# A change to a kernel

A Trainium2 kernel in Tile. Each change is traced through the code before it is run; then its result is given, and at the end why.

## The inputs

From the reference program:

~~~python
D_MODEL = 1024
BATCH = 1
SEQ = 1024
DEPTH = 2
SC_GROUPS = 8
SC_WIDTH = 512
SC_WIDTH_CONV = 3
CF_GROUPS = 8
CF_WIDTH = 512
CF_WIDTH_CONV = 31
EV_IN = 3 * SC_WIDTH + 2 * CF_WIDTH
EV_OUT_IN = SC_WIDTH + CF_WIDTH
LRU_HEADS = 8
LRU_WIDTH = 512
LRU_BLOCK = LRU_WIDTH // LRU_HEADS
LRU_CONV = 4
LRU_C = 8.0
DIL_PATTERNS = ((128, 1), (512, 4), (2048, 16))
N_DIL_GROUPS = len(DIL_PATTERNS)
DIL_HEADS = 4
DIL_HEAD_DIM = 64
DIL_OUT = DIL_HEADS * DIL_HEAD_DIM
DIL_QKV = N_DIL_GROUPS * DIL_OUT
ATTN_BLOCK = 128
OD_IN = 2 * LRU_WIDTH + 3 * DIL_QKV
OD_OUT_IN = LRU_WIDTH + DIL_OUT
D_FF = 2816
FFN_CONV = 3
N_EVEN = (DEPTH + 1) // 2
N_ODD = DEPTH // 2
EPS = 1e-6
kernel_name = "hybrid_conv_lru_dilated_trunk"
_drawn_inputs = setup_inputs
def setup_inputs(seed: int = 0) -> dict:
    key = jax.random.key(seed)
    ks = iter(jax.random.split(key, 40))
    f32 = jnp.float32
    def nrm(shape, fan_in):
        return jax.random.normal(next(ks), shape, f32) * (fan_in ** -0.5)
    def gain(shape):
        return 1.0 + 0.05 * jax.random.normal(next(ks), shape, f32)
    def bias(shape):
        return 0.01 * jax.random.normal(next(ks), shape, f32)
    u = jax.random.uniform(next(ks), (N_ODD, LRU_WIDTH), f32, minval=0.9, maxval=0.999)
    a0 = u ** (1.0 / LRU_C)
    lam = jnp.log(a0) - jnp.log1p(-a0)
    return {
        "x": jax.random.normal(next(ks), (BATCH, SEQ, D_MODEL), f32),
        "mix_norm_g": gain((DEPTH, D_MODEL)),
        "ffn_norm_g": gain((DEPTH, D_MODEL)),
        "ev_w_in": nrm((N_EVEN, D_MODEL, EV_IN), D_MODEL),
        "ev_sc_conv_w": nrm((N_EVEN, SC_WIDTH_CONV, SC_WIDTH), SC_WIDTH_CONV),
        "ev_cf_conv_w": nrm((N_EVEN, CF_WIDTH_CONV, CF_WIDTH), CF_WIDTH_CONV),
        "ev_cf_conv_b": bias((N_EVEN, CF_WIDTH)),
        "ev_cf_ln_g": gain((N_EVEN, CF_WIDTH)),
        "ev_cf_ln_b": bias((N_EVEN, CF_WIDTH)),
        "ev_w_out": nrm((N_EVEN, EV_OUT_IN, D_MODEL), EV_OUT_IN),
        "od_w_in": nrm((N_ODD, D_MODEL, OD_IN), D_MODEL),
        "od_lru_conv_w": nrm((N_ODD, LRU_CONV, LRU_WIDTH), LRU_CONV),
        "od_lru_conv_b": bias((N_ODD, LRU_WIDTH)),
        "od_lru_wa": nrm((N_ODD, LRU_HEADS, LRU_BLOCK, LRU_BLOCK), LRU_BLOCK),
        "od_lru_ba": bias((N_ODD, LRU_WIDTH)),
        "od_lru_wx": nrm((N_ODD, LRU_HEADS, LRU_BLOCK, LRU_BLOCK), LRU_BLOCK),
        "od_lru_bx": bias((N_ODD, LRU_WIDTH)),
        "od_lru_lam": lam,
        "od_q_norm_g": gain((N_ODD, DIL_HEAD_DIM)),
        "od_k_norm_g": gain((N_ODD, DIL_HEAD_DIM)),
        "od_w_out": nrm((N_ODD, OD_OUT_IN, D_MODEL), OD_OUT_IN),
        "ffn_w_gate": nrm((DEPTH, D_MODEL, D_FF), D_MODEL),
        "ffn_w_up": nrm((DEPTH, D_MODEL, D_FF), D_MODEL),
        "ffn_conv_w": nrm((DEPTH, FFN_CONV, D_FF), FFN_CONV),
        "ffn_conv_b": bias((DEPTH, D_FF)),
        "ffn_w_down": nrm((DEPTH, D_FF, D_MODEL), D_FF),
    }
def setup_inputs(seed=0):
    import zlib
    import numpy as np
    out = dict(_drawn_inputs(seed))
    spreads = {}
    factors = {'ev_cf_conv_b': 4.472,
     'ev_cf_ln_b': 8.0,
     'od_lru_conv_b': 2.811,
     'od_lru_ba': 64.0,
     'od_lru_bx': 55.104,
     'od_q_norm_g': 8.0,
     'od_k_norm_g': 8.0,
     'ffn_conv_b': 8.0}
    for name, (base, spread) in spreads.items():
        noise = np.random.default_rng([zlib.crc32(name.encode()), seed]).standard_normal(out[name].shape)
        drawn = base * np.exp(spread * noise) if base else spread * noise
        out[name] = __import__('jax').numpy.asarray(drawn.astype(out[name].dtype))
    for name, factor in factors.items():
        out[name] = (out[name] * factor).astype(out[name].dtype)
    return out
~~~

## The kernel

This version passes the check below. Parts that the changes do not touch are left out, as marked.

~~~python
import math
from contextlib import ExitStack
import numpy as np
import concourse.bass as bass
import concourse.tile as tile
from concourse import mybir
from concourse._compat import with_exitstack
F32 = mybir.dt.float32
F32R = mybir.dt.float32r
AF = mybir.ActivationFunctionType
ALU = mybir.AluOpType
AX = mybir.AxisListType
P = 128
D = 1024
S = 1024
NT = S // P
KD = D // P
EPS = 1e-6
NEG = -1.0e30
DFF = 2816
NF = DFF // P
DIL = ((128, 1), (512, 4), (2048, 16))
NH = 4
DH = 64
_C = {}
# ... lines 26 to 33 left out
NPAR = _n
U_EVIN, U_EVOUT = 0, 20
U_F = (28, 28 + 66 + 26 + 6)
U_LRU = 28 + 66
U_QKV = U_LRU + 8
U_ODOUT = U_QKV + 18
NU = U_F[1] + 66
@with_exitstack
def trunk(ctx, tc, x, wpk, par, wgate, masks, ident, out):
    nc = tc.nc
    cpool = ctx.enter_context(tc.tile_pool(name="cpool", bufs=1))
    hpool = ctx.enter_context(tc.tile_pool(name="hpool", bufs=8))
    xpool = ctx.enter_context(tc.tile_pool(name="xpool", bufs=2))
    npool = ctx.enter_context(tc.tile_pool(name="npool", bufs=1))
    dpool = ctx.enter_context(tc.tile_pool(name="dpool", bufs=1, space=bass.MemoryType.DRAM))
    uid = [0]
    def nm(s):
        uid[0] += 1
        return f"{s}_{uid[0]}"
    def h_tile():
        return hpool.tile([P, 4, 512], F32R, tag="hT", name=nm("hT"))
    def g_tile(dt=F32):
        return E["g"].tile([P, 1024], dt, tag="g", name=nm("g"))
    def x_tile(a, b):
        return xpool.tile([P, a, b], F32, tag="x", name=nm("x"))
    E = {}
    def e_tile(dt=F32):
        return E["e"].tile([P, 1024], dt, tag="e", name=nm("e"))
    def mm_tile():
        return E["mm"].tile([P, 1024], F32, tag="mm", name=nm("mm"))
    def tr_tile(shape):
        return E["tr"](shape)
    def open_w(st):
        E["w"] = st.enter_context(tc.tile_pool(name=nm("wp"), bufs=8, reuse_waits="tile"))
        E["r"] = st.enter_context(tc.tile_pool(name=nm("rp"), bufs=2, reuse_waits="tile"))
        E["g"] = st.enter_context(tc.tile_pool(name=nm("gp"), bufs=8, reuse_waits="tile"))
    def open_e(st):
        E["e"] = st.enter_context(tc.tile_pool(name=nm("ep"), bufs=7, reuse_waits="tile"))
        E["t"] = lambda: e_tile()[:, 0:512]
    def t_tile():
        return E["t"]()
    def open_ffn(st):
        for key, bufs in (("hx", 6), ("s", 6), ("r2", 2), ("tp", 5)):
            E[key] = st.enter_context(tc.tile_pool(name=nm(key + "p"), bufs=bufs, reuse_waits="tile"))
        E["t"] = lambda: E["tp"].tile([P, 512], F32, tag="tp", name=nm("tp"))
        E["u"] = st.enter_context(
            tc.tile_pool(name=nm("up"), bufs=6, space=bass.MemoryType.PSUM, reuse_waits="tile"))
        open_tr(st, 2)
    def hx_tile():
        return E["hx"].tile([P, 4, 512], F32R, tag="hx", name=nm("hx"))
    def u_tile():
        return E["u"].tile([P, 512], F32, tag="u", name=nm("u"))
    def open_psum(st, mm_bufs, tr_bufs):
        E["mm"] = st.enter_context(
            tc.tile_pool(name=nm("mmp"), bufs=mm_bufs, space=bass.MemoryType.PSUM, reuse_waits="tile"))
        open_tr(st, tr_bufs)
    def open_tr(st, tr_bufs):
        trp = st.enter_context(
            tc.tile_pool(name=nm("trp"), bufs=tr_bufs, space=bass.MemoryType.PSUM, reuse_waits="tile"))
        E["tr"] = lambda shape: trp.tile(shape, F32, tag="tr", name=nm("tr"))
    idt = cpool.tile([P, P], F32, name="idt")
    parm = cpool.tile([P, NPAR], F32, name="parm")
    msk = cpool.tile([P, 3, P], F32, name="msk")
    one1 = cpool.tile([P, P], F32, name="one1")
    nhalf = cpool.tile([P, 8], F32, name="nhalf")
    ecst = cpool.tile([P, 4], F32, name="ecst")
    stw, ste = ExitStack(), ExitStack()
    open_w(stw)
    open_e(ste)
    open_psum(ste, 3, 2)
    raws = {}
    def raw_tile():
        return E["r"].tile([P, 1024], F32, tag="raw", name=nm("raw"))
    def fetch(u):
        raw = raw_tile()
        nc.sync.dma_start(raw, wpk[u])
        return raw
    def w_tile():
        return E["w"].tile([P, 1024], F32R, tag="w", name=nm("w"))
    last_lo = [None]
    def split(raw, alloc, parts=(slice(0, 1024),)):
        hi, lo = alloc(), alloc()
        for p in parts:
            nc.scalar.copy(hi[:, p], raw[:, p])
            last_lo[0] = nc.vector.tensor_sub(lo[:, p], raw[:, p], hi[:, p].bitcast(F32))
        return hi, lo
    def load_w(u, alloc=w_tile):
        raw = raws.pop(u) if u in raws else fetch(u)
        return split(raw, alloc, cuts) if u == U_EVIN else split(raw, alloc)
    xs = [x_tile(KD, 512) for _ in range(2)]
    nc.scalar.dma_start(parm[:, 0:32], par[:, 0:32])
    raw0 = raws[U_EVIN] = raw_tile()
# ... lines 126 to 130 left out
    for i in range(1, 8):
        hf, c = i // 4, slice(2 * (i % 4), 2 * (i % 4) + 2)
        nc.sync.dma_start(xs[hf][:, c, :], x[hf, :, c, :])
        if i == 3:
            raws[U_EVIN + 1] = fetch(U_EVIN + 1)
    nc.sync.dma_start(idt, ident)
    nc.sync.dma_start(parm[:, 32:], par[:, 32:])
    nc.sync.dma_start(msk, masks)
# ... lines 139 to 141 left out
    def pc(name, i=0):
        c = _C[name] + i
        return parm[:, c:c + 1]
    xscr = [dpool.tile([2, P, KD, 512], F32, name=f"xscr{i}") for i in range(3)]
    fscr = [dpool.tile([NF, P, 1024], F32, name=f"fscr{i}") for i in range(2)]
    vscr = dpool.tile([2, S, 256], F32, name="vscr")
    ascr = dpool.tile([2, S, 264], F32, name="ascr")
    class Pair:
        def __init__(self):
            self.t = [[h_tile() for _ in range(2)] for _ in range(2)]
        def hi(self, k):
            return self.t[0][k // 4][:, k % 4, :]
        def lo(self, k):
            return self.t[1][k // 4][:, k % 4, :]
    def mm(o, l, r, st, sp):
        nc.tensor.matmul(o, lhsT=l, rhs=r, start=st, stop=sp)
    def colvec(sm, nt, scale):
        pv = tr_tile([P, nt])
        for T in range(nt):
            mm(pv[:, T:T + 1], sm[:, T * P:(T + 1) * P], one1[:, 0:1], True, True)
        rs = cpool.tile([P, nt], F32, tag=f"rs{nt}", bufs=4, name=nm("rs"))
        nc.vector.tensor_scalar(rs, pv, scale, EPS, ALU.mult, ALU.add)
        nc.gpsimd.tensor_tensor(rs, rs, nhalf[:, :nt], ALU.pow)
        return rs
    def diag(dg, rs, nt):
        for T in range(nt):
            nc.vector.tensor_scalar(dg[:, T * P:(T + 1) * P], idt, rs[:, T:T + 1], None, ALU.mult)
    class Norm:
        def __init__(self, n, xs):
            self.n, self.xs, self.acc, self.rs, self.dg, self.br = n, xs, {}, {}, {}, None
        def gain(self, c):
            return pc("ng", 8 * self.n + c)
        def stat(self, hf, c):
            xk = self.xs[hf][:, c, :]
            if hf not in self.acc:
                self.acc[hf] = npool.tile([P, 512], F32, tag="acc", name=nm("acc"))
                nc.scalar.activation(self.acc[hf], xk, AF.Square)
            else:
                sq = t_tile()
                nc.scalar.activation(sq, xk, AF.Square)
                nc.gpsimd.tensor_add(self.acc[hf], self.acc[hf], sq)
        def prep(self, hf):
            self.rs[hf] = rs = colvec(self.acc[hf], 4, 1.0 / D)
            self.dg[hf] = t_tile()
            diag(self.dg[hf], rs, 4)
        def spread(self, hf):
            ps = tr_tile([P, 512])
            mm(ps, one1, self.dg[hf][:, 0:512], True, True)
            if self.br is None:
                self.br = npool.tile([P, 1024], F32, tag="br", name=nm("br"))
            nc.scalar.copy(self.br[:, hf * 512:(hf + 1) * 512], ps)
        def part(self, hi, lo, src, scale=None):
            if scale is None:
                nc.scalar.copy(hi, src)
                nc.vector.tensor_sub(lo, src, hi.bitcast(F32))
            else:
                nc.scalar.activation(hi, src, AF.Identity, scale=scale)
                nc.vector.scalar_tensor_tensor(lo, src, scale, hi.bitcast(F32), ALU.mult, ALU.subtract)
    class Plain(Norm):
        def __init__(self, n, xs):
            super().__init__(n, xs)
            self.hT = [Pair(), None]
        def put(self, hf, c):
            if self.hT[hf] is None:
                self.hT[hf] = Pair()
            h = self.hT[hf]
            self.part(h.hi(c), h.lo(c), self.xs[hf][:, c, :], self.gain(c))
    class Fast(Norm):
        def __init__(self, n, xs):
            super().__init__(n, xs)
            self.op = {}
        def tiles(self, name):
            if name not in self.op:
                a = hx_tile if name in ("T1", "T2", "T3") else h_tile
                self.op[name] = (a(), a())
            return self.op[name]
        def split(self, name, k, src, scale=None):
            hi, lo = self.tiles(name)
            self.part(hi[:, k, :], lo[:, k, :], src, scale)
        def put(self, hf, c):
            k, low = c % 4, c < 4
            x0, x1 = self.xs[0], self.xs[hf]
            g = self.gain(c)
            if hf == 0:
                self.split("B11" if low else "B21", k, x0[:, c, :], g)
            elif low:
                t1 = x0[:, k, :]
                nc.vector.tensor_sub(t1, x1[:, k, :], t1)
                nc.scalar.activation(t1, t1, AF.Identity, scale=g)
                self.split("T1", k, t1)
            else:
                t = x0[:, k, :]
                b22 = t_tile()
                nc.scalar.activation(b22, x1[:, c, :], AF.Identity, scale=g)
                nc.vector.tensor_sub(t, b22, t)
                self.split("T2", k, t)
                t3 = x1[:, k, :]
                self.split("B22", k, b22)
                nc.vector.scalar_tensor_tensor(t3, t3, self.gain(k), b22, ALU.mult, ALU.subtract)
                self.split("T3", k, t3)
                t4 = x0[:, c, :]
                nc.vector.scalar_tensor_tensor(t4, t4, g, t, ALU.mult, ALU.subtract)
                self.split("T4", k, t4)
    def in_part(ps, w, hT, hf, hook):
        wh, wl = w
        h = hT[hf]
        o = ps[:, hf * 512:(hf + 1) * 512]
        for k in range(KD):
            hook(k)
            c = slice(k * P, (k + 1) * P)
            mm(o, wh[:, c], h.hi(k), k == 0, False)
            mm(o, wl[:, c], h.hi(k), False, False)
            mm(o, wh[:, c], h.lo(k), False, k == KD - 1)
    def in_full(ps, w, hT):
        wh, wl = w
        for k in range(KD):
            c = slice(k * P, (k + 1) * P)
            for hf in range(2):
                o = ps[:, hf * 512:(hf + 1) * 512]
                mm(o, wh[:, c], hT[hf].hi(k), k == 0, False)
                mm(o, wh[:, c], hT[hf].lo(k), False, False)
            for hf in range(2):
                o = ps[:, hf * 512:(hf + 1) * 512]
                mm(o, wl[:, c], hT[hf].hi(k), False, k == KD - 1)
    def in_first(units, norm, hooks):
        pss, ws = [], []
        for hf in range(2):
            for i, u in enumerate(units):
                if hf == 0:
                    ws.append(load_w(u))
                    pss.append(mm_tile())
                in_part(pss[i], ws[i], norm.hT, hf, lambda k: hooks.get((hf, i, k), lambda: None)())
        return pss
    def in_unit(u, hT):
        w = load_w(u)
        ps = mm_tile()
        in_full(ps, w, hT)
        return ps
    def out_pair(xs, hf, cp, parts):
        ps = mm_tile()
        n = len(parts)
        t = slice(hf * 512, (hf + 1) * 512)
        for i, ((ah, al), (wh, wl)) in enumerate(parts):
            for cc in range(2):
                c = slice((2 * cp + cc) * P, (2 * cp + cc + 1) * P)
                o = ps[:, cc * 512:(cc + 1) * 512]
                mm(o, wh[:, c], ah[:, t], i == 0, False)
                mm(o, wh[:, c], al[:, t], False, False)
                mm(o, wl[:, c], ah[:, t], False, i == n - 1)
        xv = xs[hf][:, 2 * cp:2 * cp + 2, :]
        nc.vector.tensor_add(xv, xv, ps.rearrange("p (a b) -> p a b", a=2))
    def conv_rest(t, src, ws, n):
        for j in range(1, n):
            nc.vector.scalar_tensor_tensor(t[:, j:], src[:, :S - j], ws(n - 1 - j), t[:, j:], ALU.mult, ALU.add)
    def rows4():
        t = [h_tile().rearrange("p (a b) c -> p a (b c)", b=2) for _ in range(2)]
        return [t[j // 2][:, j % 2, :] for j in range(4)]
    def r_tile():
        return g_tile(F32R)
    def spill(xs, n):
        def f(hf, c):
            nc.sync.dma_start(xscr[n][hf, :, c, :], xs[hf][:, c, :])
        return f
    class Weights:
        def __init__(self, u):
            raw = E["r2"].tile([P, 2, 1024], F32, tag="raw", name=nm("raw"))
            nc.sync.dma_start(raw, wpk[u:u + 2].rearrange("u p c -> p u c"))
            self.s = {"A11": raw[:, 0, 0:512], "A12": raw[:, 0, 512:1024],
                      "A21": raw[:, 1, 0:512], "A22": raw[:, 1, 512:1024]}
        SUMS = {"S1": ("A21", "A22", ALU.add), "S2": ("S1", "A11", ALU.subtract),
                "S4": ("A12", "S2", ALU.subtract), "S3": ("A21", "A11", ALU.subtract)}
        def get(self, name):
            if name not in self.s:
                a, b, op = self.SUMS[name]
                self.s[name] = t_tile()
                nc.vector.tensor_tensor(self.s[name], self.s[a], self.s[b], op)
            w = E["s"].tile([P, 2, 512], F32R, tag="s", name=nm("s"))
            nc.scalar.copy(w[:, 0, :], self.s[name])
            nc.vector.tensor_sub(w[:, 1, :], self.s[name], w[:, 0, :].bitcast(F32))
            return w
    def product(bank, w, b, first):
        bh, bl = b
        for k in range(4):
            c = slice(k * P, (k + 1) * P)
            for j, (l, r) in enumerate(((w[:, 0, c], bh), (w[:, 0, c], bl), (w[:, 1, c], bh))):
                nc.tensor.matmul(bank, lhsT=l, rhs=r[:, k, :], start=first and k + j == 0,
                                 stop=k == 3 and j == 2, skip_group_check=True)
    def gate_up(layer, f, norm):
        w, op, br = Weights(U_F[layer] + 2 * f), norm.op, norm.br
        X, Y, Z = u_tile(), u_tile(), u_tile()
        ws = x_tile(4, 1024)
        g, t, a = ws[:, 0, :], ws[:, 1, :], ws[:, 0, :]
        s1, s5, s6 = ws[:, 2, 0:512], ws[:, 2, 512:1024], ws[:, 3, 0:512]
        lo, hi = slice(0, 512), slice(512, 1024)
        product(X, w.get("A11"), op["B11"], True)
        nc.scalar.copy(s1, X)
        yield
        product(Y, w.get("A12"), op["B21"], True)
        nc.vector.tensor_add(g[:, lo], s1, Y)
        yield
        product(Z, w.get("S1"), op["T1"], True)
        nc.scalar.copy(s5, Z)
        yield
        product(X, w.get("S2"), op["T2"], False)
        nc.scalar.copy(s6, X)
        yield
        product(Z, w.get("S4"), op["B22"], False)
        nc.vector.tensor_add(g[:, hi], s6, Z)
        nc.vector.tensor_mul(g, g, norm.br)
        nc.scalar.activation(t, g, AF.Identity, bias=pc(f"fb{layer}", f), scale=pc(f"fw{layer}", 44 + f))
        conv_rest(t, g, lambda i: pc(f"fw{layer}", 22 * i + f), 3)
        nc.scalar.activation(t, t, AF.Silu)
        nc.vector.tensor_mul(t, t, norm.br)
        yield
        product(X, w.get("S3"), op["T3"], False)
        nc.vector.tensor_add(s5, s5, X)
        yield
        product(X, w.get("A22"), op["T4"], False)
        nc.vector.tensor_mul(a[:, lo], t[:, lo], X)
        nc.vector.tensor_mul(a[:, hi], t[:, hi], s5)
        nc.sync.dma_start(fscr[layer][f], a)
        yield
    PASSES = ([(0, c) for c in range(6)], [(0, 6), (0, 7)] + [(1, c) for c in range(4)],
              [(1, c) for c in range(4, 8)])
    def ffn(layer, norm, xin, make, between):
        gen = {f: gate_up(layer, f, norm) for f in range(NF)}
        order = [0, 0, 1, 1, 0, 1, 0, 0, 0, 1, 0, 1, 1]
        for f in range(2, NF):
            order += [f, f - 1] + [f] * 5
        order.append(NF - 1)
        for n, f in enumerate(order):
            next(gen[f])
            if n == 5:
                norm.prep(1)
            elif n == 6:
                norm.spread(1)
        xs, done = {}, None
        for pi, keys in enumerate(PASSES):
            halves = sorted({hf for hf, _ in keys})
            for hf in halves:
                if hf not in xs:
                    xs[hf] = x_tile(KD, 512)
                    for cp in range(4):
                        c = slice(2 * cp, 2 * cp + 2)
                        nc.sync.dma_start(xs[hf][:, c, :], xin[hf, :, c, :])
            banks = [u_tile() for _ in keys]
            nw, na = P * len(keys), 512 * len(halves)
            runs = []
            for hf, c in keys:
                if runs and runs[-1][1] == c:
                    runs[-1][1] = c + 1
                else:
                    runs.append([c, c + 1])
            for f in range(NF):
                if pi == 2 and f == 5:
                    between(done)
                raw = E["r2"].tile([P, 2048], F32, tag="raw", name=nm("raw"))
                o = 0
                for c0, c1 in runs:
                    n = (c1 - c0) * P
                    nc.sync.dma_start(raw[:, o:o + n], wpk[U_F[layer] + 44 + f, :, c0 * P:c1 * P])
                    o += n
                nc.sync.dma_start(raw[:, o:o + na], fscr[layer][f, :, halves[0] * 512:halves[0] * 512 + na])
                al = h_tile if pi == 0 and f < 2 else hx_tile
                wh, wl = [al().rearrange("p a b -> p (a b)")[:, 0:nw + na] for _ in range(2)]
                nc.scalar.copy(wh, raw[:, 0:nw + na])
                nc.vector.tensor_sub(wl, raw[:, 0:nw + na], wh.bitcast(F32))
                for j, (hf, c) in enumerate(keys):
                    cs = slice(j * P, (j + 1) * P)
                    t0 = nw + (hf - halves[0]) * 512
                    ts = slice(t0, t0 + 512)
                    mm(banks[j], wh[:, cs], wh[:, ts], f == 0, False)
                    mm(banks[j], wh[:, cs], wl[:, ts], False, False)
                    mm(banks[j], wl[:, cs], wh[:, ts], False, f == NF - 1)
            if done is None:
                done = make(xs)
            for j, (hf, c) in enumerate(keys):
                nc.vector.tensor_add(xs[hf][:, c, :], xs[hf][:, c, :], banks[j])
                done(hf, c)
        return done
    def mixer0(xs, norm, hooks):
        hT = norm.hT
        us, taps, ptaps = [], [], []
        NPT = 9
        def cf_evac(j, pa, pg):
            sg, t = e_tile(), g_tile()
            nc.vector.tensor_mul(sg, norm.br, pg)
            nc.scalar.activation(sg, sg, AF.Sigmoid)
            nc.gpsimd.tensor_mul(sg, sg, norm.br)
            nc.vector.tensor_mul(t, sg, pa)
            u = e_tile()
            nc.scalar.activation(u, t, AF.Identity, bias=pc("cfb", j), scale=pc("cfw", 4 * 30 + j))
            us.append(u)
            def dve(s):
                return lambda: nc.vector.scalar_tensor_tensor(
                    u[:, s:], t[:, :S - s], pc("cfw", 4 * (30 - s) + j), u[:, s:], ALU.mult, ALU.add)
            box = {}
            def pool(s):
                def f():
                    w = pc("cfw", 4 * (30 - s) + j)
                    if s == 1:
                        box["a"] = g_tile()
                        nc.gpsimd.memset(box["a"][:, 0:1], 0.0)
                        nc.scalar.activation(box["a"][:, 1:], t[:, :S - 1], AF.Identity, scale=w)
                    else:
                        tmp = e_tile()
                        nc.scalar.activation(tmp[:, s:], t[:, :S - s], AF.Identity, scale=w)
                        nc.gpsimd.tensor_add(box["a"][:, s:], box["a"][:, s:], tmp[:, s:])
                return f
            ptaps.extend(pool(s) for s in range(1, NPT + 1))
            taps.extend(dve(s) for s in range(NPT + 1, 31))
            taps.append(lambda: nc.vector.tensor_add(u, u, box["a"]))
        def run(n, m):
            for _ in range(min(m, len(ptaps))):
                ptaps.pop(0)()
            for _ in range(min(n, len(taps))):
                taps.pop(0)()
        cf = [U_EVIN + i for i in range(8)]
        pa0, pg0, pa1 = in_first(cf[:3], norm, hooks)
# ... lines 461 to 472 left out
        for j in range(4):
            u = U_EVIN + 8 + 3 * j
            pcv = in_unit(u, hT)
            c = e_tile()
            nc.vector.tensor_mul(c, norm.br, pcv)
            nc.gpsimd.tensor_mul(c, c, norm.br)
            run(6, 3)
            px = in_unit(u + 1, hT)
            nc.vector.tensor_mul(c, c, px)
            t = e_tile()
            nc.scalar.activation(t, c, AF.Identity, scale=pc("scw", 8 + j))
            conv_rest(t, c, lambda i: pc("scw", 4 * i + j), 3)
            nc.gpsimd.tensor_mul(t, t, norm.br)
# ... lines 486 to 492 left out
        def out_sc(i):
            out_pair(xs, i // 4, i % 4, parts)
        def colsum(on, sm):
            ps = mm_tile()
            for hf in range(2):
                s = slice(hf * 512, (hf + 1) * 512)
                mm(ps[:, s], on, sm[:, s], True, True)
            return ps
# ... lines 501 to 506 left out
        sq = e_tile()
# ... lines 508 to 516 left out
        for T in (1, 2, 3):
            out_sc(T)
        rs = colvec(sq, 8, 1.0 / 512.0)
        dg = e_tile()
        diag(dg, rs, 8)
        for T in (4, 5):
# ... lines 523 to 532 left out
        for T in (6, 7):
            out_sc(T)
        return [(ycf[k], load_w(U_EVOUT + 4 + k)) for k in range(4)]
    def lru(norm):
        hT = norm.hT
        lam = parm[:, _C["lam"]:_C["lam"] + 4]
        sp = cpool.tile([P, 4], F32, name="sp")
        ab = cpool.tile([P, 4], F32, name="ab")
        z = cpool.tile([P, 4], F32, name="zz")
        z2 = cpool.tile([P, 4], F32, name="z2")
# ... lines 543 to 560 left out
        def conv(j, px):
            xc = xca[:, j, :]
            xb = e_tile()
            nc.vector.tensor_mul(xb, norm.br, px)
            nc.scalar.activation(xc, xb, AF.Identity, bias=pc("lrb", j), scale=pc("lrw", 12 + j))
            conv_rest(xc, xb, lambda i: pc("lrw", 4 * i + j), 4)
            return xc, split(xc, lambda: e_tile(F32R))
# ... lines 568 to 585 left out
        def recip(r, ix, rc):
            for q in range(4):
                s = slice(q * 256, (q + 1) * 256)
                nc.vector.tensor_scalar(rc[:, s], r[:, s], 1.0, None, ALU.add)
                nc.vector.reciprocal(rc[:, s], rc[:, s])
        def scan(r, ix, rc):
            nc.scalar.activation(r, r, AF.Sqrt)
            nc.vector.scalar_tensor_tensor(r, r, 2.0, rc, ALU.mult, ALU.mult)
            nc.gpsimd.tensor_mul(ix, ix, r)
            nc.vector.tensor_scalar(rc, rc, 2.0, -1.0, ALU.mult, ALU.add)
            nc.vector.tensor_tensor_scan(r, rc, ix, 0.0, ALU.mult, ALU.add)
            return r
# ... lines 598 to 617 left out
    def attention(ys, norm1, st):
        hT = norm1.hT
        sp_ = st.enter_context(tc.tile_pool(name="attsb", bufs=2, reuse_waits="tile"))
        pS = st.enter_context(tc.tile_pool(name="pS", bufs=2, space=bass.MemoryType.PSUM, reuse_waits="tile"))
        pT_ = st.enter_context(tc.tile_pool(name="pT", bufs=2, space=bass.MemoryType.PSUM, reuse_waits="tile"))
        pM = st.enter_context(tc.tile_pool(name="pM", bufs=2, space=bass.MemoryType.PSUM, reuse_waits="tile"))
        def small(shape, tag, bufs=4, dt=F32):
            return sp_.tile(shape, dt, tag=tag, bufs=bufs, name=nm(tag))
        def pt_tile(shape):
            return pT_.tile(shape, F32, tag="pt", name=nm("pt"))
        def project(g, which, consume):
# ... lines 629 to 631 left out
            for tt in range(4):
                ps = pM.tile([P, 2, 256], F32, tag="pm", name=nm("pq"))
                for q in range(2):
                    T = 2 * tt + q
# ... lines 636 to 652 left out
        def undefer():
            while defer:
                defer.pop(0)()
        def rstd(T):
            return norm1.rs[T // 4][:, T % 4:T % 4 + 1]
        def scaled(tt, dv, ps):
            for q in range(2):
                nc.scalar.activation(dv[:, q, :], ps[:, q, :], AF.Identity, scale=rstd(2 * tt + q))
# ... lines 661 to 677 left out
                def turn():
                    qf = qn.rearrange("p a b -> p (a b)")
                    tp = pt_tile([P, 2, 2, P])
                    for pr in range(2):
                        for q in range(2):
                            nc.tensor.transpose(
                                tp[:, pr, q, :], qf[:, q * 256 + pr * P:q * 256 + (pr + 1) * P], idt)
                    for pr in range(2):
                        src = tp[:, pr].rearrange("p q t -> p (q t)").rearrange("p (i r) -> p r i", r=d)
                        n = 256 // d
                        dv = dst[pr].rearrange("p (r i) -> p r i", r=d)[:, :, tt * n:(tt + 1) * n]
                        nc.scalar.activation(dv, src, AF.Identity, scale=gcol)
# ... lines 690 to 693 left out
            def consume(tt, ps):
                if g == 0:
                    dv = dst[tt // 2].rearrange("p (b c) -> p b c", c=256)[:, 2 * (tt % 2):2 * (tt % 2) + 2, :]
                    scaled(tt, dv, ps)
                else:
                    vs = small([P, 2, 256], "k2", 3)
                    scaled(tt, vs, ps)
                    nc.sync.dma_start(
                        vscr[g - 1, tt * 256:(tt + 1) * 256, :].rearrange("(q p) c -> p q c", p=P), vs)
# ... lines 703 to 716 left out
        def qkv(g, box):
            box["v"] = [g_tile(), g_tile()]
            kq = x_tile(4, 1024)
            box["k"], box["q"] = [kq[:, 0, :], kq[:, 1, :]], [kq[:, 2, :], kq[:, 3, :]]
            yield from v_proj(g, box["v"])
            yield from qk_proj(g, 1, box["k"])
            yield from qk_proj(g, 0, box["q"])
        def blocks(g):
            d = DIL[g][1]
            L = S // d
            if g == 2:
                return [(m * P, 1) for m in range(8)]
            return [(r * L + b * P, 2 if b else 1) for r in range(d) for b in range(L // P)]
        def attend(g, box, bi, consume):
# ... lines 731 to 733 left out
            def scores():
                sc = t["sc"] = pS.tile([P, 2, 2, 256], F32, tag="S", name=nm("S"))
# ... lines 736 to 759 left out
            def turn():
                sm = t["sm"]
                pT = t["pT"] = small([P, 2, 4, P], "pT", 2)
                for kk in range(nk):
                    tp = pt_tile([P, 4, P])
                    for h in range(NH):
                        nc.tensor.transpose(tp[:, h, :], sm[:, h, kk * P:(kk + 1) * P], idt)
                    if kk == 0:
                        nc.scalar.copy(pT[:, kk], tp)
                    else:
                        nc.vector.tensor_copy(pT[:, kk], tp)
            def values():
                o = t["sc"][:, 0].rearrange("p a b -> p (a b)")[:, 0:256]
                pT, res = t["pT"], t["res"]
                for h in range(NH):
                    for kk in range(nk):
                        vb = bi - (nk - 1) + kk
                        c = (vb % 4) * 256 + h * DH
                        mm(o[:, h * DH:(h + 1) * DH], pT[:, kk, h, :], vs[vb // 4][:, c:c + DH],
                           kk == 0, kk == nk - 1)
                nc.scalar.copy(res[:, 0:256], o)
                return consume(bi, res)
            return scores, turn, values
        qgs = cpool.tile([P, 1], F32, name="qgs")
        nc.vector.tensor_scalar(qgs, pc("qg"), DH ** -0.5, None, ALU.mult)
        def spill_att(g):
            d = DIL[g][1]
            def f(bi, res):
                dst = ascr[g - 1]
                if g == 1:
                    r, b = bi // 2, bi % 2
                    nc.sync.dma_start(dst.rearrange("(b i r) c -> b r i c", i=P, r=d)[b, r], res)
                else:
                    for rr in range(2):
                        nc.sync.dma_start(dst.rearrange("(i r) c -> r i c", r=d)[2 * bi + rr],
                                          res[rr * 64:(rr + 1) * 64, :])
            return f
        def run(gen, n=1):
            for _ in range(n):
                if next(gen, 0) == 0:
                    return False
            return True
        def weave(att, gen):
            att[0][0]()
            for i in range(8):
# ... lines 805 to 822 left out
        xs = {}
        def reload(hf, after):
            xs[hf] = x_tile(KD, 512)
            nc.vector.tensor_copy(xs[hf][:, 0:KD:2, 0:1].rearrange("p a b -> p (a b)"), after)
            for cp in range(4):
                c = slice(2 * cp, 2 * cp + 2)
                nc.sync.dma_start(xs[hf][:, c, :], xscr[1][hf, :, c, :])
# ... lines 830 to 835 left out
        R = {}
        def fetch_R(T):
            R[T] = small([P, 2, 264], "R", 2)
            nc.sync.dma_start(R[T], ascr[:, T * P:(T + 1) * P, :].rearrange("g p c -> p g c"))
        at = {}
        def combine(bi, res):
            rg = R[bi]
            M = small([P, 4], "M")
# ... lines 844 to 856 left out
            for g in range(3):
                nc.gpsimd.tensor_mul(vw[g], vw[g], e[:, g, :].unsqueeze(2).broadcast_to([P, 4, DH]))
            nc.gpsimd.tensor_add(vw[0], vw[0], vw[1])
            nc.vector.tensor_add(vw[0], vw[0], vw[2])
            if bi % 2 == 0:
                at[bi // 2] = E["g"].tile([P, 4, 256], F32R, tag="g", name=nm("at"))
            aq = at[bi // 2]
            o = slice((bi % 2) * P, (bi % 2 + 1) * P)
            def turn():
                tp = pt_tile([P, 2, P])
                for c in range(2):
                    nc.tensor.transpose(tp[:, c, :], rg[:, 0, c * P:(c + 1) * P], idt)
                nc.scalar.copy(aq[:, 0:2, o], tp)
                nc.vector.tensor_sub(aq[:, 2:4, o], tp, aq[:, 0:2, o].bitcast(F32))
            return turn
        def out_lru(hf, c):
            ps = pM.tile([P, 512], F32, tag="pm", name=nm("pl"))
            t = slice(hf * 512, (hf + 1) * 512)
            cs = slice(c * P, (c + 1) * P)
            for i, ((ah, al), (wh, wl)) in enumerate(plru):
                mm(ps, wh[:, cs], ah[:, t], i == 0, False)
                mm(ps, wh[:, cs], al[:, t], False, False)
                mm(ps, wl[:, cs], ah[:, t], False, i == 3)
            nc.vector.tensor_add(xs[hf][:, c, :], xs[hf][:, c, :], ps)
        def out_att(q, cp):
            ps = pM.tile([P, 2, 256], F32, tag="pm", name=nm("pa"))
            for cc in range(2):
                cs = slice((2 * cp + cc) * P, (2 * cp + cc + 1) * P)
                for i, (wh, wl) in enumerate(patt):
                    mm(ps[:, cc, :], wh[:, cs], at[q][:, i, :], i == 0, False)
                    mm(ps[:, cc, :], wh[:, cs], at[q][:, 2 + i, :], False, False)
                    mm(ps[:, cc, :], wl[:, cs], at[q][:, i, :], False, i == 1)
            xv = xs[q // 2][:, 2 * cp:2 * cp + 2, (q % 2) * 256:(q % 2 + 1) * 256]
            nc.vector.tensor_add(xv, xv, ps)
        norm = Fast(3, xs)
        keep = spill(xs, 2)
        E["tr"] = pt_tile
        E["t"] = lambda: small([P, 512], "k2", 3)
        att = [attend(0, box[0], bi, combine) for bi in range(8)]
        nmx, tn = {}, {}
# ... lines 897 to 901 left out
        for n in range(10):
# ... lines 903 to 914 left out
            for fn, *a in f[1:]:
                fn(*a)
            if n in (7, 8):
                for c in range(4 * (n - 7), 4 * (n - 7) + 4):
                    keep(0, c)
                    norm.stat(0, c)
                    norm.put(0, c)
            if 1 <= n <= 8:
                tn[n - 1] = att[n - 1][2]()
            if 2 <= n <= 9:
                tn[n - 2]()
            if n == 9:
                norm.prep(0)
        for cp in range(4):
            out_att(3, cp)
            if cp == 0:
                norm.spread(0)
            for c in (2 * cp, 2 * cp + 1):
                keep(1, c)
                norm.stat(1, c)
        return norm
    norm = Plain(0, xs)
    for hf in range(2):
        for c in range(KD):
            norm.put(hf, c)
    for c in range(KD):
        norm.stat(0, c)
    def second():
        norm.spread(0)
        for c in range(KD):
            norm.stat(1, c)
    parts = mixer0(xs, norm, {(0, 2, 4): lambda: norm.prep(0), (1, 0, 0): second,
                              (1, 1, 4): lambda: norm.prep(1), (1, 2, 2): lambda: norm.spread(1)})
    norm2 = Fast(2, xs)
    keep = spill(xs, 0)
    for hf in range(2):
        for cp in range(4):
            out_pair(xs, hf, cp, parts)
            if (hf, cp) == (1, 0):
                norm2.prep(0)
            elif (hf, cp) == (1, 1):
                norm2.spread(0)
            for c in (2 * cp, 2 * cp + 1):
                keep(hf, c)
                norm2.stat(hf, c)
                if hf == 0:
                    norm2.put(hf, c)
    ste.close()
    stw.close()
    def ffn_phase(layer, norm, make, between):
        st = ExitStack()
        open_ffn(st)
        for c in range(KD):
            norm.put(1, c)
        ffn(layer, norm, xscr[2 * layer], make, between)
        st.close()
    box = {}
    def to_mixer1(xs):
        n, keep = Plain(1, xs), spill(xs, 1)
        box["n"] = n
        def f(hf, c):
            keep(hf, c)
            n.stat(hf, c)
            n.put(hf, c)
        return f
    def between0(done):
        box["n"].prep(0)
        box["n"].spread(0)
    ffn_phase(0, norm2, to_mixer1, between0)
    norm = box["n"]
    stw, ste = ExitStack(), ExitStack()
    open_w(stw)
    open_e(ste)
    open_psum(ste, 3, 2)
    ys = lru(norm)
    ste.close()
    st = ExitStack()
    norm = attention(ys, norm, st)
    st.close()
    stw.close()
    def to_out(xs):
        return lambda hf, c: nc.sync.dma_start(out[hf, :, c, :], xs[hf][:, c, :])
    ffn_phase(1, norm, to_out, lambda done: None)
def _stationary(w):
    k, n = w.shape
    return w.reshape(k // P, P, n // P, P).transpose(2, 1, 0, 3).reshape(n // P, P, k)
def _moving(w):
    return w.reshape(w.shape[0] // P, P, w.shape[1])
def _chan(v):
    v = v.reshape(-1, v.shape[-1] // P, P)
    return v.transpose(2, 0, 1).reshape(P, -1)
def _pack(a):
# ... lines 1007 to 1012 left out
    units += list(_moving(a["ev_w_out"][0]))
    def ffn(l):
        g, u = _stationary(a["ffn_w_gate"][l]), _stationary(a["ffn_w_up"][l])
        r = []
        for f in range(NF):
            r += [g[f], u[f]]
        return r + list(_moving(a["ffn_w_down"][l]))
    units += ffn(0)
    w = a["od_w_in"][0]
    units += list(_stationary(w[:, :1024]))
# ... lines 1023 to 1027 left out
    units += list(_moving(a["od_w_out"][0]))
    units += ffn(1)
    wpk = np.stack(units)
    par = np.concatenate(
        [_chan(a["mix_norm_g"]), _chan(a["ffn_norm_g"]), _chan(a["ev_sc_conv_w"][0]), _chan(a["ev_cf_conv_w"][0]), _chan(a["ev_cf_conv_b"]),
         _chan(a["ev_cf_ln_g"]), _chan(a["ev_cf_ln_b"]), _chan(a["od_lru_conv_w"][0]),
         _chan(a["od_lru_conv_b"]), _chan(a["od_lru_ba"]), _chan(a["od_lru_bx"]), _chan(a["od_lru_lam"]),
         np.tile(a["od_q_norm_g"][0], 2)[:, None], np.tile(a["od_k_norm_g"][0], 2)[:, None],
# ... lines 1036 to 1042 left out
    wg = wg.reshape(P, 1024)
    q = np.arange(P)[:, None]
    k = np.arange(P)[None, :]
    m = np.zeros((P, 3, P), np.float32)
    m[:, 0] = np.where(k >= q, 0.0, NEG)
    m[:, 1] = np.where(k <= q, 0.0, NEG)
    m[:, 2] = np.where((k <= q) & (k // 64 == q // 64), 0.0, NEG)
    x = a["x"][0].reshape(2, 512, KD, P).transpose(0, 3, 2, 1)
    return {"x": x, "wpk": wpk, "par": par, "wgate": wg, "masks": m,
            "ident": np.eye(P, dtype=np.float32)}
def kernel(**inputs):
# ... lines 1054 to 1058 left out
    for name, a in packed.items():
        a = np.ascontiguousarray(a)
        arrays[f"in_{name}_dram"] = a
        args.append(nc.dram_tensor(f"in_{name}_dram", a.shape, F32, kind="ExternalInput").ap())
    args.append(nc.dram_tensor("out_0_dram", (2, P, KD, 512), F32, kind="ExternalOutput").ap())
# ... lines 1064 to 1068 left out
~~~

## The check

Each version is built for the chip and then run in the instruction-level simulator with its race detector on. The run must end, and the outputs must be finite and agree with the reference within bounds. A version can fail by a data race, a semaphore race, a deadlock, NaN or inf, wrong values, a read of memory that it has not written, or a refusal by the build. The simulator fills memory that was never written with NaN and refuses most reads of bytes that still belong to an earlier tile. Tile gives a tile its slot at its first write; tiles of one tag take their slots in the order in which the code first writes them, while other ready work may be reordered; a deadlock over slots is found when the kernel is built.

## Change 1, to the kernel above

~~~diff
--- before.py
+++ after.py
@@ -73,14 +73,19 @@
     def t_tile():
         return E["t"]()
     def open_ffn(st):
-        for key, bufs in (("hx", 6), ("s", 6), ("r2", 2), ("tp", 5)):
-            E[key] = st.enter_context(tc.tile_pool(name=nm(key + "p"), bufs=bufs, reuse_waits="tile"))
+        for key, bufs, side in (("hx", 4, "left"), ("hy", 2, "right"), ("tp", 6, "right")):
+            E[key] = st.enter_context(tc.tile_pool(name=nm(key + "p"), bufs=bufs, side=side, reuse_waits="tile"))
         E["t"] = lambda: E["tp"].tile([P, 512], F32, tag="tp", name=nm("tp"))
         E["u"] = st.enter_context(
             tc.tile_pool(name=nm("up"), bufs=6, space=bass.MemoryType.PSUM, reuse_waits="tile"))
         open_tr(st, 2)
-    def hx_tile():
-        return E["hx"].tile([P, 4, 512], F32R, tag="hx", name=nm("hx"))
+    def open_gate(st):
+        for key, bufs in (("r2", 2), ("s", 6)):
+            E[key] = st.enter_context(tc.tile_pool(name=nm(key + "p"), bufs=bufs, side="left", reuse_waits="tile"))
+    def open_down(st):
+        E["rd"] = st.enter_context(tc.tile_pool(name=nm("rdp"), bufs=5, side="left", reuse_waits="tile"))
+    def hx_tile(key="hx"):
+        return E[key].tile([P, 4, 512], F32R, tag=key, name=nm(key))
     def u_tile():
         return E["u"].tile([P, 512], F32, tag="u", name=nm("u"))
     def open_psum(st, mm_bufs, tr_bufs):
@@ -165,7 +170,7 @@
         return rs
     def diag(dg, rs, nt):
         for T in range(nt):
-            nc.vector.tensor_scalar(dg[:, T * P:(T + 1) * P], idt, rs[:, T:T + 1], None, ALU.mult)
+            nc.scalar.activation(dg[:, T * P:(T + 1) * P], idt, AF.Identity, scale=rs[:, T:T + 1])
     class Norm:
         def __init__(self, n, xs):
             self.n, self.xs, self.acc, self.rs, self.dg, self.br = n, xs, {}, {}, {}, None
@@ -179,7 +184,7 @@
             else:
                 sq = t_tile()
                 nc.scalar.activation(sq, xk, AF.Square)
-                nc.gpsimd.tensor_add(self.acc[hf], self.acc[hf], sq)
+                nc.vector.tensor_add(self.acc[hf], self.acc[hf], sq)
         def prep(self, hf):
             self.rs[hf] = rs = colvec(self.acc[hf], 4, 1.0 / D)
             self.dg[hf] = t_tile()
@@ -212,35 +217,36 @@
             self.op = {}
         def tiles(self, name):
             if name not in self.op:
-                a = hx_tile if name in ("T1", "T2", "T3") else h_tile
+                a = {"T1": lambda: hx_tile("hy"), "T2": hx_tile, "T3": hx_tile}.get(name, h_tile)
                 self.op[name] = (a(), a())
             return self.op[name]
         def split(self, name, k, src, scale=None):
             hi, lo = self.tiles(name)
             self.part(hi[:, k, :], lo[:, k, :], src, scale)
-        def put(self, hf, c):
-            k, low = c % 4, c < 4
-            x0, x1 = self.xs[0], self.xs[hf]
-            g = self.gain(c)
-            if hf == 0:
-                self.split("B11" if low else "B21", k, x0[:, c, :], g)
-            elif low:
+        def put0(self, c):
+            self.split("B11" if c < 4 else "B21", c % 4, self.xs[0][:, c, :], self.gain(c))
+        def put1(self):
+            x0, x1 = self.xs[0], self.xs[1]
+            for k in range(4):
                 t1 = x0[:, k, :]
                 nc.vector.tensor_sub(t1, x1[:, k, :], t1)
-                nc.scalar.activation(t1, t1, AF.Identity, scale=g)
+                nc.scalar.activation(t1, t1, AF.Identity, scale=self.gain(k))
                 self.split("T1", k, t1)
-            else:
+            b22 = [t_tile() for _ in range(4)]
+            for k in range(4):
                 t = x0[:, k, :]
-                b22 = t_tile()
-                nc.scalar.activation(b22, x1[:, c, :], AF.Identity, scale=g)
-                nc.vector.tensor_sub(t, b22, t)
+                nc.scalar.activation(b22[k], x1[:, 4 + k, :], AF.Identity, scale=self.gain(4 + k))
+                nc.vector.tensor_sub(t, b22[k], t)
                 self.split("T2", k, t)
+            for k in range(4):
+                self.split("B22", k, b22[k])
+            for k in range(4):
                 t3 = x1[:, k, :]
-                self.split("B22", k, b22)
-                nc.vector.scalar_tensor_tensor(t3, t3, self.gain(k), b22, ALU.mult, ALU.subtract)
+                nc.vector.scalar_tensor_tensor(t3, t3, self.gain(k), b22[k], ALU.mult, ALU.subtract)
                 self.split("T3", k, t3)
-                t4 = x0[:, c, :]
-                nc.vector.scalar_tensor_tensor(t4, t4, g, t, ALU.mult, ALU.subtract)
+            for k in range(4):
+                t4 = x0[:, 4 + k, :]
+                nc.vector.scalar_tensor_tensor(t4, t4, self.gain(4 + k), x0[:, k, :], ALU.mult, ALU.subtract)
                 self.split("T4", k, t4)
     def in_part(ps, w, hT, hf, hook):
         wh, wl = w
@@ -306,15 +312,20 @@
         def __init__(self, u):
             raw = E["r2"].tile([P, 2, 1024], F32, tag="raw", name=nm("raw"))
             nc.sync.dma_start(raw, wpk[u:u + 2].rearrange("u p c -> p u c"))
+            self.made = {}
             self.s = {"A11": raw[:, 0, 0:512], "A12": raw[:, 0, 512:1024],
                       "A21": raw[:, 1, 0:512], "A22": raw[:, 1, 512:1024]}
         SUMS = {"S1": ("A21", "A22", ALU.add), "S2": ("S1", "A11", ALU.subtract),
                 "S4": ("A12", "S2", ALU.subtract), "S3": ("A21", "A11", ALU.subtract)}
+        def early(self, name):
+            self.made[name] = self.get(name)
         def get(self, name):
             if name not in self.s:
                 a, b, op = self.SUMS[name]
                 self.s[name] = t_tile()
                 nc.vector.tensor_tensor(self.s[name], self.s[a], self.s[b], op)
+            if name in self.made:
+                return self.made.pop(name)
             w = E["s"].tile([P, 2, 512], F32R, tag="s", name=nm("s"))
             nc.scalar.copy(w[:, 0, :], self.s[name])
             nc.vector.tensor_sub(w[:, 1, :], self.s[name], w[:, 0, :].bitcast(F32))
@@ -326,8 +337,8 @@
             for j, (l, r) in enumerate(((w[:, 0, c], bh), (w[:, 0, c], bl), (w[:, 1, c], bh))):
                 nc.tensor.matmul(bank, lhsT=l, rhs=r[:, k, :], start=first and k + j == 0,
                                  stop=k == 3 and j == 2, skip_group_check=True)
-    def gate_up(layer, f, norm):
-        w, op, br = Weights(U_F[layer] + 2 * f), norm.op, norm.br
+    def gate_up(layer, f, norm, w):
+        w, op = w or Weights(U_F[layer] + 2 * f), norm.op
         X, Y, Z = u_tile(), u_tile(), u_tile()
         ws = x_tile(4, 1024)
         g, t, a = ws[:, 0, :], ws[:, 1, :], ws[:, 0, :]
@@ -364,17 +375,34 @@
     PASSES = ([(0, c) for c in range(6)], [(0, 6), (0, 7)] + [(1, c) for c in range(4)],
               [(1, c) for c in range(4, 8)])
     def ffn(layer, norm, xin, make, between):
-        gen = {f: gate_up(layer, f, norm) for f in range(NF)}
+        st, st2 = ExitStack(), ExitStack()
+        open_ffn(st)
+        open_gate(st2)
+        w = [Weights(U_F[layer] + 2 * f) for f in range(2)]
+        for name in ("A11", "A12"):
+            for f in range(2):
+                w[f].early(name)
+        norm.put1()
+        gen = {f: gate_up(layer, f, norm, w[f] if f < 2 else None) for f in range(NF)}
         order = [0, 0, 1, 1, 0, 1, 0, 0, 0, 1, 0, 1, 1]
+        if 0 not in norm.rs:
+            norm.prep(0)
         for f in range(2, NF):
             order += [f, f - 1] + [f] * 5
         order.append(NF - 1)
         for n, f in enumerate(order):
             next(gen[f])
-            if n == 5:
+            if n == 0:
+                if norm.br is None:
+                    norm.spread(0)
+                for c in range(8):
+                    norm.stat(1, c)
+            elif n == 5:
                 norm.prep(1)
-            elif n == 6:
+            elif n == 7:
                 norm.spread(1)
+        st2.close()
+        open_down(st2)
         xs, done = {}, None
         for pi, keys in enumerate(PASSES):
             halves = sorted({hf for hf, _ in keys})
@@ -395,14 +423,14 @@
             for f in range(NF):
                 if pi == 2 and f == 5:
                     between(done)
-                raw = E["r2"].tile([P, 2048], F32, tag="raw", name=nm("raw"))
+                raw = E["rd"].tile([P, 2048], F32, tag="raw", name=nm("raw"))
                 o = 0
                 for c0, c1 in runs:
                     n = (c1 - c0) * P
                     nc.sync.dma_start(raw[:, o:o + n], wpk[U_F[layer] + 44 + f, :, c0 * P:c1 * P])
                     o += n
                 nc.sync.dma_start(raw[:, o:o + na], fscr[layer][f, :, halves[0] * 512:halves[0] * 512 + na])
-                al = h_tile if pi == 0 and f < 2 else hx_tile
+                al = h_tile if pi == 0 and f < 2 else (lambda: hx_tile("hy")) if f % 3 == 2 else hx_tile
                 wh, wl = [al().rearrange("p a b -> p (a b)")[:, 0:nw + na] for _ in range(2)]
                 nc.scalar.copy(wh, raw[:, 0:nw + na])
                 nc.vector.tensor_sub(wl, raw[:, 0:nw + na], wh.bitcast(F32))
@@ -418,7 +446,8 @@
             for j, (hf, c) in enumerate(keys):
                 nc.vector.tensor_add(xs[hf][:, c, :], xs[hf][:, c, :], banks[j])
                 done(hf, c)
-        return done
+        st2.close()
+        st.close()
     def mixer0(xs, norm, hooks):
         hT = norm.hT
         us, taps, ptaps = [], [], []
@@ -918,20 +947,15 @@
                 for c in range(4 * (n - 7), 4 * (n - 7) + 4):
                     keep(0, c)
                     norm.stat(0, c)
-                    norm.put(0, c)
+                    norm.put0(c)
             if 1 <= n <= 8:
                 tn[n - 1] = att[n - 1][2]()
             if 2 <= n <= 9:
                 tn[n - 2]()
-            if n == 9:
-                norm.prep(0)
         for cp in range(4):
             out_att(3, cp)
-            if cp == 0:
-                norm.spread(0)
             for c in (2 * cp, 2 * cp + 1):
                 keep(1, c)
-                norm.stat(1, c)
         return norm
     norm = Plain(0, xs)
     for hf in range(2):
@@ -950,24 +974,17 @@
     for hf in range(2):
         for cp in range(4):
             out_pair(xs, hf, cp, parts)
-            if (hf, cp) == (1, 0):
+            if (hf, cp) == (1, 1):
                 norm2.prep(0)
-            elif (hf, cp) == (1, 1):
+            elif (hf, cp) == (1, 2):
                 norm2.spread(0)
             for c in (2 * cp, 2 * cp + 1):
                 keep(hf, c)
-                norm2.stat(hf, c)
                 if hf == 0:
-                    norm2.put(hf, c)
+                    norm2.stat(0, c)
+                    norm2.put0(c)
     ste.close()
     stw.close()
-    def ffn_phase(layer, norm, make, between):
-        st = ExitStack()
-        open_ffn(st)
-        for c in range(KD):
-            norm.put(1, c)
-        ffn(layer, norm, xscr[2 * layer], make, between)
-        st.close()
     box = {}
     def to_mixer1(xs):
         n, keep = Plain(1, xs), spill(xs, 1)
@@ -980,7 +997,7 @@
     def between0(done):
         box["n"].prep(0)
         box["n"].spread(0)
-    ffn_phase(0, norm2, to_mixer1, between0)
+    ffn(0, norm2, xscr[0], to_mixer1, between0)
     norm = box["n"]
     stw, ste = ExitStack(), ExitStack()
     open_w(stw)
@@ -994,7 +1011,7 @@
     stw.close()
     def to_out(xs):
         return lambda hf, c: nc.sync.dma_start(out[hf, :, c, :], xs[hf][:, c, :])
-    ffn_phase(1, norm, to_out, lambda done: None)
+    ffn(1, norm, xscr[2], to_out, lambda done: None)
 def _stationary(w):
     k, n = w.shape
     return w.reshape(k // P, P, n // P, P).transpose(2, 1, 0, 3).reshape(n // P, P, k)
~~~

### Trace

1. Hunks in order.
- `open_ffn`: SBUF pools become `hx` 4 (left), `hy` 2 (right), `tp` 6 (right). New `open_gate` (`r2` 2, `s` 6, left) and `open_down` (`rd` 5, left). `hx_tile` takes a pool key.
- `diag`: moves from VectorE `tensor_scalar` to ScalarE `activation` with pointer scale `rs[:, T:T + 1]`.
- `Norm.stat`: the add into tag `acc` moves from GpSimd to VectorE.
- `Fast`: T1 takes tag `hy`; `put` is split into `put0` and `put1`, which holds four `tp` tiles `b22`.
- `Weights`: `early` and `made` pre-split A11 and A12 into tag `s`.
- `gate_up`: takes an optional `w`.
- `ffn`: opens its own pools, calls `norm.put1()`, then inside the order loop `spread(0)`, `stat(1, c)` at n == 0, `prep(1)` at n == 5, `spread(1)` at n == 7; swaps `r2`/`s` for `rd`.
- Down pass: `raw` from `rd`; f % 3 == 2 uses `hy`; both stacks closed at the end.
- `attention` tail: `put0`; `prep(0)`, `spread(0)` and `stat(1, c)` removed.
- After `mixer0`: `prep(0)` and `spread(0)` one trip later; `stat(1, c)` removed.
- `ffn_phase` removed; `ffn` called with `xscr[0]` and `xscr[2]`.

2. SBUF per partition. Before, in the FFN: `hx` 6 × 8 KiB = 48, `s` 6 × 4 = 24, `r2` 2 × 8 = 16, `tp` 5 × 2 = 10, total 98 KiB. After, gate phase: 32 + 16 + 12 + 16 + 24 = 100 KiB. Down phase: 32 + 16 + 12 + `rd` 5 × 8 = 100 KiB. The mixer phase of the passing code holds `w` 32, `r` 8, `g` 32, `e` 28 = 100 KiB on the same permanent pools, so the peak is unchanged. On the left side `hx` opens first, `r2` and `s` close before `rd` opens, and `st2` closes before `st`, so the closing order is a stack.

3. `diag` on ScalarE: input `idt` and output `dg` are fp32 SBUF, the scale is a `[128,1]` column of `rs`. The Trainium skill page "ScalarE: Activation LUTs" allows a per-partition pointer as scale. `rs` is last written by `nc.gpsimd.tensor_tensor(rs, rs, nhalf[:, :nt], ALU.pow)`, a tile dependency that Tile orders. The VectorE add in `stat` has both inputs starting at partition 0, so no quadrant hazard arises.

4. Does `put1` give the same operands as the old `put(1, c)`? With g the gains: T1[k] = g_k(x1_k − x0_k), left in `x0[:, k, :]`. T2[k] = b22_k − T1_k, left in `x0[:, k, :]`. T3[k] = g_k x1_k − b22_k, written into `t3 = x1[:, k, :]`. T4[k] = g_{4+k} x0_{4+k} − T2_k. All four match the old formulas. The line to carry forward: `t3 = x1[:, k, :]` followed by `scalar_tensor_tensor(t3, t3, ...)` overwrites chunks 0 to 3 of `xs[1]` in place.

5. Who reads `xs[1]` afterwards? In the old code `norm2.stat(hf, c)` for hf = 1 ran in the `out_pair` loop, before `norm.put(1, c)` in `ffn_phase`, so it squared the true residual. In the new code the order in `ffn` is `norm.put1()`, then `next(gen[0])` at n = 0, then `for c in range(8): norm.stat(1, c)`. `stat` reads `xk = self.xs[hf][:, c, :]`. Trip c = 0: `acc` = Square of g_0 x1_0 − g_4 x1_4, not of x1_0. Trips c = 1 to 3: the same with chunk pairs (1,5), (2,6), (3,7). Trips c = 4 to 7: `x1[:, 4 + k, :]` is only read by `put1`, so these are right. Tile records a read after write from program order, so the Square waits for the T3 write on every schedule; no race, only the wrong operand. With gains near 1 and chunks of similar variance v, chunks 0 to 3 contribute about 2v each: the mean square is 1.5v instead of v, and `rs[1]` is about 0.82 of the right value. `spread(1)` puts it in `br[:, 512:1024]`, which scales `g` and `t` for tokens 512 to 1023. The sum is of squares plus `EPS`, so the result stays finite. The fault is in both layers. `keep(1, c)` spills the residual before `put1`, so the residual path is intact.

6. Does the moved read deadlock tag `x` (2 slots, `xs[0]` and `xs[1]`)? `ws` of f = 0 is first written by `nc.scalar.copy(s1, X)` at n = 0 and needs one slot. `xs[0]` is last read in `put1` by the T4 split, traced earlier, so it can be released. `ws` of f = 1 is written at n = 2 and needs the slot of `xs[1]`, whose last readers are now the eight stats traced at n = 0. Their needs are `acc` and `tp`. Tag `acc` has one slot held by `acc[0]`, released by `colvec` in `prep(0)`: in the `out_pair` loop for layer 0, and by `if 0 not in norm.rs: norm.prep(0)` for layer 1, both before n = 0. No cycle closes.

7. Tag `tp`, 6 slots. `b22` takes four, all freed within `put1` once T3 is formed; B22 and T4 need four `hT` slots beside B11 and B21, eight in all, as many as `hpool` has. In layer 1 `dg[0]` is a fifth tile, freed by `spread(0)` at n = 0. The seven `sq` tiles rotate. Later live tiles: S1 of f = 0 (n = 4), S1 of f = 1 and `dg[1]` (n = 5), S2 of f = 0 (n = 6); `dg[1]` is freed at n = 7. Four at most there, under six.

8. Is `br` complete before its read? Order: n = 0,1 are f = 0 stages 1,2; n = 4 stage 3; n = 6 stage 4; n = 7 stage 4 is not repeated: order[6], order[7], order[8] are all 0, giving stages 4, 5, 6. Count for f = 0: n = 0, 1, 4, 6, 7 are its first five trips, so stage 5 runs at n = 7. Stage 5 holds `nc.vector.tensor_mul(g, g, norm.br)` over all 1024 columns.

9. This changes the finding. The loop body is `next(gen[f])` first, then `elif n == 7: norm.spread(1)`. At n = 7 the stage-5 code of f = 0 is traced before `spread(1)`, so `tensor_mul(g, g, norm.br)` and `tensor_mul(t, t, norm.br)` read `br[:, 512:1024]` before `nc.scalar.copy(self.br[:, hf * 512:(hf + 1) * 512], ps)` writes it; that write is ordered after the reads. The old `n == 6` put the write one trip ahead. For `norm2`, `self.br` is a new tile of tag `br` in `npool` (one slot), of which `spread(0)` wrote only columns 0 to 511. Columns 512 to 1023 still hold the `br` of `Plain(0, xs)`, fully written by its two spreads. The simulator refuses most reads of bytes that still belong to an earlier tile, this `tensor_mul`'s included, so layer 0, f = 0, n = 7 stops there.

10. Remaining places. Tag `s`: four early tiles are consumed at n = 0 to 3 out of six slots, and `made.pop` returns each once. Down pass: `hy` has two slots for `wh`, `wl` at f = 2, 5, ..., 20, freed by the last T1 product; `hx` has four for the others, except f = 0 and 1 of the first pass, which take `h_tile`. In layer 1 `prep(0)` uses the `tp` and `tr` allocators that `open_ffn` has just set.

11. Ranking. The wrong statistic of step 5 is computed first, but it is finite and would show only at the final comparison. The read in step 9 is certain on every schedule and is met in the first FFN, before any output exists. The forecast is a refused read of the upper half of `br`, which still holds the previous tile's data.

Verdict before the run: it reads memory that it has not written, or goes out of bounds (chance of passing: 2 in 100).

### Result

The version read memory that it had not written, or went out of bounds.

~~~text
RuntimeError: Attempt to read data for sbuf tensor br_255_2198 (id: 216) accessed memory that's potentially conflicting with
  - br_41_292 (line 196, id: 41)
~~~

## Trying a fix

Step 9 found it: br_255_2198 is `norm2`'s `br`, and br_41_292 the first norm's, whose bytes fill the unwritten upper half. `spread(1)` must be traced before stage 5 of f = 0. Step 5's finite fault needs mending too: chunks 0 to 3 squared before `put1`.

~~~diff
--- before.py
+++ after.py
@@ -383,9 +383,11 @@
             for f in range(2):
                 w[f].early(name)
+        if 0 not in norm.rs:
+            norm.prep(0)
+        for c in range(4):
+            norm.stat(1, c)
         norm.put1()
         gen = {f: gate_up(layer, f, norm, w[f] if f < 2 else None) for f in range(NF)}
         order = [0, 0, 1, 1, 0, 1, 0, 0, 0, 1, 0, 1, 1]
-        if 0 not in norm.rs:
-            norm.prep(0)
         for f in range(2, NF):
             order += [f, f - 1] + [f] * 5
@@ -396,9 +398,9 @@
                 if norm.br is None:
                     norm.spread(0)
-                for c in range(8):
+                for c in range(4, 8):
                     norm.stat(1, c)
             elif n == 5:
                 norm.prep(1)
-            elif n == 7:
+            elif n == 6:
                 norm.spread(1)
         st2.close()
~~~

At n = 6 the upper half of `br` is written before stage 5 reads it at n = 7. Chunks 0 to 3 are squared unchanged; `put1` never overwrites chunks 4 to 7. `prep(0)` still releases `acc[0]` first. In layer 1 `dg[0]` plus four `b22` tiles take five of six `tp` slots, so no deadlock is expected. The remaining risk is a later fault that the early stop hid. Chance of passing: 87 in 100.

The patched version passed the check.

The run confirms a build and outputs within bounds, not behaviour on a chip, where the patched version was not run. The patch cures both faults; neither mend was tested alone. It gives up the `n == 7` placement, and four stats, with layer 1's `prep(0)`, now come before `put1`. By the code, calling `spread(1)` before `next(gen[f])` at n = 7 would also do for `br` (not run). "`put1` never overwrites chunks 4 to 7" holds for `xs[1]`; T4 overwrites those of `xs[0]`.

## Why change 1 failed

The rule comes from the code: in `ffn` each trip runs `next(gen[f])` before its hook, so a hook protects only what later trips trace. A read takes its data from the writes traced before it. The passing kernel was protected by `elif n == 6`, one trip ahead of the full-width multiply.

The second fault has the same rule: a statistic must be traced before its operand is overwritten in place. For both `Fast` norms, whose `put` overwrites in place, the passing kernel squared `xs[1]` before any `put(1, c)`.

By the code, a chip would be harmed: f = 0 would scale tokens 512 to 1023 by the previous norm's factors (not run).

The trace in hindsight. Steps 8 and 9 decided it.

The failing version was built and ran as far as the refused read, which settles the space sums of step 2 and the slot counts of steps 6, 7 and 10 as far as the build checks them. Step 2 assumed how `side=` pools are placed, which is not printed. The wrong statistic of step 5 (1.5v, factor about 0.82) was not run alone; the patched version does not have it.

To carry over. When a hook keyed on a trip number is moved in a loop that advances generators, count the trips to find the stage traced at that number and whether the hook runs before or after it. Every part of a tile filled in halves must be written before the first full-width read.
